# A change to a kernel

A Trainium2 kernel in Tile for eight cores. Each change is traced through the code before it is run; then its result is given, and at the end why.

## The inputs

From the reference program:

~~~python
D_MODEL = 1024
BATCH = 1
SEQ = 256
DEPTH = 1
D_RNN = 1024
RG_BLOCKS = 4
RG_BW = D_RNN // RG_BLOCKS
CONV_W = 4
RG_C = 8.0
N_HEADS = 16
N_KV = 4
HEAD_DIM = 64
HPG = N_HEADS // N_KV
CMP_LEN = 32
CMP_STRIDE = 16
CMP_HID = 256
SEL_LEN = 64
SEL_TOPN = 16
WINDOW = 512
Q_BLK = 64
D_FF = -(-8 * D_MODEL // (3 * 256)) * 256
EPS = 1e-6
FORCE_SCORE = 1e6
Q_W = N_HEADS * HEAD_DIM
KV_W = N_KV * HEAD_DIM
IN_SPLITS = (D_RNN, D_RNN, Q_W, KV_W, KV_W, KV_W, KV_W, KV_W, KV_W, 3 * N_HEADS, 2 * D_MODEL)
D_IN = sum(IN_SPLITS)
kernel_name = "hawk_nsa_parallel_gated_hybrid"
_drawn_inputs = setup_float32
def setup_float32(seed: int = 0) -> dict:
    key = jax.random.key(0)
    ks = jax.random.split(key, 32)
    f32 = jnp.float32
    L = DEPTH
    def nrm(k, shape, fan_in):
        return jax.random.normal(k, shape, f32) * (fan_in ** -0.5)
    a0 = jax.random.uniform(ks[8], (L, D_RNN), f32, 0.9, 0.999)
    return {
        "x": jax.random.normal(ks[0], (BATCH, SEQ, D_MODEL), f32),
        "norm1": 1.0 + 0.02 * jax.random.normal(ks[1], (L, D_MODEL), f32),
        "w_in": nrm(ks[2], (L, D_MODEL, D_IN), D_MODEL),
        "conv_w": nrm(ks[3], (L, CONV_W, D_RNN), CONV_W),
        "conv_b": 0.01 * jax.random.normal(ks[4], (L, D_RNN), f32),
        "rg_wa": nrm(ks[5], (L, RG_BLOCKS, RG_BW, RG_BW), RG_BW),
        "rg_ba": 0.01 * jax.random.normal(ks[6], (L, D_RNN), f32),
        "rg_wi": nrm(ks[7], (L, RG_BLOCKS, RG_BW, RG_BW), RG_BW),
        "rg_bi": 0.01 * jax.random.normal(ks[9], (L, D_RNN), f32),
        "rg_lambda": jnp.log(a0) - jnp.log1p(-a0),
        "q_norm": 1.0 + 0.02 * jax.random.normal(ks[10], (L, HEAD_DIM), f32),
        "k_norm": 1.0 + 0.02 * jax.random.normal(ks[11], (L, 3, HEAD_DIM), f32),
        "cmp_pos_k": 0.02 * jax.random.normal(ks[12], (L, CMP_LEN, HEAD_DIM), f32),
        "cmp_pos_v": 0.02 * jax.random.normal(ks[13], (L, CMP_LEN, HEAD_DIM), f32),
        "cmp_k_w1": nrm(ks[14], (L, CMP_LEN * HEAD_DIM, CMP_HID), CMP_LEN * HEAD_DIM),
        "cmp_k_w2": nrm(ks[15], (L, CMP_HID, HEAD_DIM), CMP_HID),
        "cmp_v_w1": nrm(ks[16], (L, CMP_LEN * HEAD_DIM, CMP_HID), CMP_LEN * HEAD_DIM),
        "cmp_v_w2": nrm(ks[17], (L, CMP_HID, HEAD_DIM), CMP_HID),
        "w_rg_out": nrm(ks[18], (L, D_RNN, D_MODEL), D_RNN),
        "w_nsa_out": nrm(ks[19], (L, Q_W, D_MODEL), Q_W),
        "w_o": nrm(ks[20], (L, D_MODEL, D_MODEL), D_MODEL),
        "norm2": 1.0 + 0.02 * jax.random.normal(ks[21], (L, D_MODEL), f32),
        "w_gate": nrm(ks[22], (L, D_MODEL, D_FF), D_MODEL),
        "w_up": nrm(ks[23], (L, D_MODEL, D_FF), D_MODEL),
        "w_down": nrm(ks[24], (L, D_FF, D_MODEL), D_FF),
    }
def setup_float32(seed=0):
    import zlib
    import numpy as np
    out = dict(_drawn_inputs(seed))
    spreads = {}
    factors = {'norm1': 6.776,
     'conv_b': 7.174,
     'rg_ba': 38.505,
     'rg_bi': 34.521,
     'q_norm': 8.0,
     'k_norm': 8.0,
     'cmp_pos_k': 41.208,
     'cmp_pos_v': 64.0,
     'norm2': 13.037}
    for name, (base, spread) in spreads.items():
        noise = np.random.default_rng([zlib.crc32(name.encode()), seed]).standard_normal(out[name].shape)
        drawn = base * np.exp(spread * noise) if base else spread * noise
        out[name] = __import__('jax').numpy.asarray(drawn.astype(out[name].dtype))
    for name, factor in factors.items():
        out[name] = (out[name] * factor).astype(out[name].dtype)
    return out
def setup_inputs():
    return {k: jnp.asarray(v).astype(jnp.bfloat16) for k, v in setup_float32(0).items()}
~~~

## The kernel

This version passes the check below. Parts that the changes do not touch are left out, as marked.

~~~python
import contextlib
import concourse.bass as bass
from concourse import mybir
from concourse.masks import make_identity
F32 = mybir.dt.float32
BF = mybir.dt.bfloat16
ALU = mybir.AluOpType
ACTF = mybir.ActivationFunctionType
AX = mybir.AxisListType
C8 = ("core_a", "core_b", "hbm")
C4 = ("core_a", "core_b")
GROUPS = [list(range(8))]
def input_shard_spec():
    return {
        "conv_w": (None, None, C4),
        "conv_b": (None, C4),
        "rg_wa": (None, C4, None, "hbm"),
        "rg_wi": (None, C4, None, "hbm"),
        "rg_ba": (None, C8),
        "rg_bi": (None, C8),
        "rg_lambda": (None, C8),
        "w_rg_out": (None, C8, None),
# ... lines 23 to 27 left out
def kernel(tc, ins, outs):
    nc = tc.nc
    V, S, G, T, SP = nc.vector, nc.scalar, nc.gpsimd, nc.tensor, nc.sync
# ... lines 31 to 41 left out
    ):
        def ps(shape, dt=F32, name="p", tag="a"):
            pool = {"a": pool_a, "s": pool_s, "r": pool_r, "c": pool_c}[tag]
            return pool.tile(shape, dt, name=name, tag=tag)
        order = contextlib.ExitStack()
        order.enter_context(tc.manual_schedule())
        xin = act.tile([128, 2, 1024], BF, name="xin")
        prow1 = cst.tile([8, 128], BF, name="prow1")
        prowA = cst.tile([12, 128], BF, name="prowA")
        prowB = cst.tile([36, 128], BF, name="prowB")
        prow2 = cst.tile([8, 128], BF, name="prow2")
        lamc = cst.tile([128, 1], BF, name="lamc")
        SP.dma_start(out=xin[:, 0], in_=x[0, 0:128])
        S.dma_start(out=xin[:, 1], in_=x[0, 128:256])
        S.dma_start(out=prow1[:], in_=ins["norm1"][0].rearrange("(k p) -> k p", p=128))
        S.dma_start(out=lamc[:], in_=ins["rg_lambda"][0].rearrange("(p o) -> p o", o=1))
        sp_pid = SP.snap(SP.partition_id())
        sp_grp = SP.snap(sp_pid // 2)
        ident = cst.tile([128, 128], BF, name="ident")
        make_identity(nc, ident[:])
        one1 = cst.tile([128, 2], F32, name="one1")
        V.memset(one1[:], 1.0)
        V.memset(prowB[:], 0.0)
        ones = cst.tile([128, 128], BF, name="ones")
        V.memset(ones[:], 1.0)
        wz = cst.tile([128, 512], BF, name="wz")
        V.memset(wz[:], 0.0)
        def preload(func, after, name):
            d = cst.tile([128, 1], F32, name=name)
            S.activation(out=d[:], in_=after, func=func, scale=0.0, bias=1.0)
        def warm(n, tag="r"):
            p = ps([128, 512], name="pwarm", tag=tag)
            for _ in range(n):
                T.matmul(p[:], lhsT=ones[:], rhs=wz[:], start=True, stop=True)
# ... lines 76 to 84 left out
        w_q = wts.tile([128, 8, 128], BF, name="w_q")
        w_nat = wts.tile([128, 8, 304], BF, name="w_nat")
        w_rx = wts.tile([128, 8, 256], BF, name="w_rx")
        w_ry = wts.tile([128, 8, 128], BF, name="w_ry")
        w_kv = wts.tile([128, 8, 3, 64], BF, name="w_kv")
        w_mg = wts.tile([128, 8, 2, 128], BF, name="w_mg")
        KV0 = 3072
        w_c1 = wts.tile([128, 2, 16, 256], BF, name="w_c1")
        w_c2 = wts.tile([128, 2, 2, 64], BF, name="w_c2")
        w_a = wts.tile([128, 2, 2, 128], BF, name="w_a")
        w_ro = wts.tile([128, 1024], BF, name="w_ro")
        w_no = wts.tile([128, 1024], BF, name="w_no")
        SP.dma_start(out=w_q[:], in_=wi[:, :, bass.ds(sp_pid * 128 + 2048, 128)])
        SP.dma_start(out=w_rx[:], in_=wi[:, :, bass.ds(sp_grp * 256, 256)])
        SP.dma_start(out=w_a[:, 0], in_=ins["rg_wa"][0, 0].rearrange("(k p) n -> p k n", p=128))
        SP.dma_start(out=w_a[:, 1], in_=ins["rg_wi"][0, 0].rearrange("(k p) n -> p k n", p=128))
        for dst, src in ((0, 2), (1, 4), (2, 3), (3, 5)):
            SP.dma_start(out=w_nat[:, :, dst * 64:(dst + 1) * 64],
                         in_=wi[:, :, bass.ds(sp_grp * 64 + (KV0 + src * 256), 64)])
        SP.dma_start(out=w_nat[:, :, 256:304], in_=wi[:, :, 4608:4656])
        for m in range(2):
            SP.dma_start(out=w_kv[:, :, m, :], in_=wi[:, :, bass.ds(sp_grp * 64 + (KV0 + m * 256), 64)])
        SP.dma_start(out=w_c1[:, 0], in_=ins["cmp_k_w1"][0].rearrange("(j p) h -> p j h", p=128))
        SP.dma_start(out=w_c2[:, 0], in_=ins["cmp_k_w2"][0].rearrange("(j p) h -> p j h", p=128))
        SP.dma_start(out=w_ry[:], in_=wi[:, :, bass.ds(sp_pid * 128 + 1024, 128)])
        SP.dma_start(out=w_c1[:, 1], in_=ins["cmp_v_w1"][0].rearrange("(j p) h -> p j h", p=128))
        SP.dma_start(out=w_c2[:, 1], in_=ins["cmp_v_w2"][0].rearrange("(j p) h -> p j h", p=128))
        SP.dma_start(out=w_mg[:, :, 0, :], in_=wi[:, :, bass.ds(sp_pid * 128 + 4656, 128)])
        SP.dma_start(out=w_ro[:], in_=ins["w_rg_out"][0])
        SP.dma_start(out=w_mg[:, :, 1, :], in_=wi[:, :, bass.ds(sp_pid * 128 + 5680, 128)])
        SP.dma_start(out=w_no[:], in_=ins["w_nsa_out"][0])
        xown = act.tile([128, 1024], BF, name="xown")
        V.memset(xown[:], 0.0)
        SP.dma_start(out=xown[0:32, :], in_=x[0, bass.ds(sp_pid * 32, 32), :])
        w_o = wts.tile([128, 8, 1024], BF, name="w_o")
        SP.dma_start(out=w_o[:, 0:4], in_=ins["w_o"][0, 0:512].rearrange("(k p) n -> p k n", p=128))
        SP.dma_start(out=w_o[:, 4:8], in_=ins["w_o"][0, 512:1024].rearrange("(k p) n -> p k n", p=128))
        w_g = wts.tile([128, 8, 352], BF, name="w_g")
        SP.dma_start(out=w_g[:], in_=ins["w_gate"][0].rearrange("(k p) n -> p k n", p=128))
        w_u = wts.tile([128, 8, 352], BF, name="w_u")
        SP.dma_start(out=w_u[:], in_=ins["w_up"][0].rearrange("(k p) n -> p k n", p=128))
        w_d = wts.tile([128, 3, 1024], BF, name="w_d")
        SP.dma_start(out=w_d[:, 0:2, :], in_=ins["w_down"][0, 0:256].rearrange("(k p) n -> p k n", p=128))
        SP.dma_start(out=w_d[0:96, 2, :], in_=ins["w_down"][0, 256:352])
        mhalf = cst.tile([128, 8], F32, name="mhalf")
        V.memset(mhalf[:], -0.5)
        qz = act.tile([128, 4, 256], BF, name="qz")
        V.memset(qz[:], 0.0)
        perm = cst.tile([128, 128], BF, name="perm")
        V.tensor_copy(perm[:, 0:64], ident[:, 64:128])
        V.tensor_copy(perm[:, 64:128], ident[:, 0:64])
        bones = cst.tile([128, 2], BF, name="bones")
        V.memset(bones[:], 0.0)
        V.memset(bones[0:64, 0:1], 1.0)
        V.memset(bones[64:128, 1:2], 1.0)
        mask = cst.tile([128, 128], BF, name="mask")
# ... lines 141 to 143 left out
        zx = act.tile([128, 2, 260], BF, name="zx")
        V.memset(zx[:, :, 0:3], 0.0)
        cb = ps([128, 512], name="cb", tag="c")
        warm(4)
        par1 = cst.tile([128, 8], F32, name="par1")
        ssx = act.tile([128, 2], F32, name="ssx")
        sq = tmp.tile([128, 1024], BF, name="sq")
        S.activation(out=sq[:], in_=xin[:, 0, :], func=ACTF.Square, accum_out=ssx[:, 0:1])
        pTs = [ps([128, 2, 256], BF, name="pT", tag=t) for t in "sssr"]
        def x_trans(i):
            for k in range(8):
                T.transpose(pTs[k // 2][:, k % 2, i * 128:(i + 1) * 128], xin[:, i, k * 128:(k + 1) * 128], ident[:])
        def pT(k):
            return pTs[k // 2][:, k % 2, :]
# ... lines 158 to 161 left out
        sq = tmp.tile([128, 1024], BF, name="sq")
        V.tensor_tensor_reduce(out=sq[:], in0=xin[:, 1, :], in1=xin[:, 1, :], scale=1.0, scalar=0.0,
                               op0=ALU.mult, op1=ALU.add, accum_out=ssx[:, 1:2])
        V.tensor_copy(par1[:], pps1[:])
        V.tensor_scalar(out=ssx[:], in0=ssx[:], scalar1=1.0 / 1024, scalar2=1e-6, op0=ALU.mult, op1=ALU.add)
        rsx = act.tile([128, 2], F32, name="rsx")
        G.tensor_tensor(out=rsx[:], in0=ssx[:], in1=mhalf[:, 0:2], op=ALU.pow)
        eqk = act.tile([128, 2], F32, name="eqk")
        V.tensor_scalar(out=eqk[:], in0=ssx[:], scalar1=1e-6, scalar2=None, op0=ALU.mult)
        hT = act.tile([128, 8, 256], BF, name="hT")
        def projT(w, name, tag="a"):
            p = ps([128, 256], name=name, tag=tag)
            for k in range(8):
                T.matmul(p[:], lhsT=w(k), rhs=hT[:, k, :], start=(k == 0), stop=(k == 7))
            return p
        sp = cst.tile([128, 1], F32, name="sp")
        S.activation(out=sp[:], in_=lamc[:], func=ACTF.Softplus, scale=-1.0)
# ... lines 179 to 184 left out
        sp4 = cst.tile([128, 2], F32, name="sp4")
        hrs = act.tile([128, 2], F32, name="hrs")
        dg = act.tile([128, 2, 2, 128], BF, name="dg")
        Rb = act.tile([128, 256], F32, name="Rb")
        parA = cst.tile([128, 12], F32, name="parA")
        parB = cst.tile([128, 36], F32, name="parB")
        gk = cst.tile([128, 2], F32, name="gk")
        hb = cst.tile([128, 2], F32, name="hb")
        cdiag = cst.tile([128, 8, 128], BF, name="cdiag")
        ident2 = cst.tile([128, 32], BF, name="ident2")
        g2h = cst.tile([128, 8], F32, name="g2h")
        cmask = cst.tile([128, 2, 15], BF, name="cmask")
        cval = cst.tile([128, 2], F32, name="cval")
        gtv = act.tile([128, 2, 2], F32, name="gtv")
        posb = cst.tile([128, 32], BF, name="posb")
        kcT = act.tile([128, 15], BF, name="kcT")
        vc = act.tile([128, 64], BF, name="vc")
        pcT = act.tile([128, 4, 128], BF, name="pcT")
        pcn = act.tile([128, 4, 16], BF, name="pcn")
        blk = act.tile([128, 2, 16, 15], BF, name="blk")
        G.affine_select(out=mask[:], in_=mask[:], compare_op=ALU.is_ge, fill=-1e30, base=0,
                        pattern=[[-1, 128]], channel_multiplier=1)
        pA, pB, pR = cb[:, 208:220], cb[:, 220:256], cb[:, 256:512]
        def params_a():
            T.matmul(pA, lhsT=prowA[:], rhs=ident[0:12, 0:12], start=True, stop=True)
            V.tensor_copy(parA[:], pA)
            V.tensor_scalar(out=sp4[:, 0:1], in0=sp[:], scalar1=4.0, scalar2=None, op0=ALU.mult)
            V.tensor_scalar(out=sp4[:, 1:2], in0=sp[:], scalar1=-4.0, scalar2=None, op0=ALU.mult)
            V.tensor_scalar(out=hb[:], in0=parA[:, 10:12], scalar1=0.5, scalar2=None, op0=ALU.mult)
        def params_b():
            T.matmul(pB, lhsT=prowB[:], rhs=ident[0:36, 0:36], start=True, stop=True)
            T.matmul(cb[:, 200:208], lhsT=prow2[:], rhs=ident[0:8, 0:8], start=True, stop=True)
        def params_b2():
            V.tensor_copy(parB[:], pB)
            V.tensor_copy(posb[:], pB[:, 4:36])
            V.tensor_scalar(out=g2h[:], in0=cb[:, 200:208], scalar1=0.5, scalar2=None, op0=ALU.mult)
            V.tensor_scalar(out=gk[:, 0:1], in0=parB[:, 0:1], scalar1=parB[:, 1:2], scalar2=0.125, op0=ALU.mult, op1=ALU.mult)
            V.tensor_scalar(out=gk[:, 1:2], in0=parB[:, 0:1], scalar1=parB[:, 2:3], scalar2=0.125, op0=ALU.mult, op1=ALU.mult)
        def diag_r():
            for i in range(2):
                V.tensor_scalar(out=dg[:, 0, i, :], in0=ident[:], scalar1=rsx[:, i:i + 1], scalar2=None, op0=ALU.mult)
            for i in range(2):
                V.scalar_tensor_tensor(out=dg[:, 1, i, :], in0=ident[:], scalar=rsx[:, i:i + 1], in1=dg[:, 0, i, :],
                                       op0=ALU.mult, op1=ALU.subtract)
        def bcast_r():
            for l in range(2):
                T.matmul(pR, lhsT=ones[:], rhs=dg[:, l].rearrange("p a b -> p (a b)"), start=(l == 0), stop=(l == 1))
            S.copy(Rb[:], pR)
        qsq = act.tile([128, 256], BF, name="qsq")
        def q_ev():
            V.tensor_copy(qz[0:64, 0, :], pq[0:64, :])
            V.tensor_copy(qz[64:128, 3, :], pq[64:128, :])
        rq = act.tile([128, 2, 2], F32, name="rq")
        rq0 = act.tile([128, 4], F32, name="rq0")
        pqss = []
        def q_swap():
            pqs = ps([128, 256], name="pqs", tag="s")
            T.matmul(pqs[:], lhsT=perm[:], rhs=qz[:, 0, :], start=True, stop=False)
            T.matmul(pqs[:], lhsT=perm[:], rhs=qz[:, 3, :], start=False, stop=True)
            pqss.append(pqs)
        def q_rms():
            prq = ps([128, 4], name="prq", tag="s")
            for i in range(2):
                T.matmul(prq[:, 2 * i:2 * i + 2], lhsT=qsq[:, i * 128:(i + 1) * 128], rhs=bones[:], start=True, stop=True)
            for i in range(2):
                V.tensor_scalar(out=rq0[:, 2 * i:2 * i + 2], in0=prq[:, 2 * i:2 * i + 2], scalar1=1.0 / 64,
                                scalar2=eqk[:, i:i + 1], op0=ALU.mult, op1=ALU.add)
        kT = act.tile([128, 256], BF, name="kT")
        vN = act.tile([128, 2, 128], BF, name="vN")
        gth = act.tile([128, 2, 48], F32, name="gth")
        ssk = act.tile([128, 4], F32, name="ssk")
        rk = act.tile([128, 4], F32, name="rk")
        gt = act.tile([128, 2, 3, 2], F32, name="gt")
        pns = []
        def nat(i):
            p = ps([128, 304], name="pnat", tag="s")
            for k in range(8):
                T.matmul(p[:], lhsT=hT[:, k, i * 128:(i + 1) * 128], rhs=w_nat[:, k, :], start=(k == 0), stop=(k == 7))
            pns.append(p)
        def nat_ev(i):
            p = pns[i]
            kk = tmp.tile([128, 128], F32, name="kk")
            V.tensor_copy(kk[:], p[:, 0:128])
            for a in range(2):
                sk = tmp.tile([128, 64], BF, name="sk")
                V.tensor_tensor_reduce(out=sk[:], in0=kk[:, a * 64:(a + 1) * 64], in1=kk[:, a * 64:(a + 1) * 64], scale=1.0, scalar=0.0,
                                       op0=ALU.mult, op1=ALU.add, accum_out=ssk[:, 2 * i + a:2 * i + a + 1])
            kks.append(kk)
            V.tensor_scalar(out=ssk[:, 2 * i:2 * i + 2], in0=ssk[:, 2 * i:2 * i + 2], scalar1=1.0 / 64,
# ... lines 274 to 276 left out
        def nat_g(i):
            S.activation(out=gth[:, i, :], in_=pns[i][:, 256:304], func=ACTF.Tanh, scale=hrs[:, i:i + 1])
            if i == 1:
                S.activation(out=vN[:, i, :], in_=pns[i][:, 128:256], func=ACTF.Copy, scale=rsx[:, i:i + 1])
        kks = []
        kns = []
        def k_norm(i):
            kn = tmp.tile([128, 128], BF, name="kn")
            for a in range(2):
                V.tensor_scalar(out=kn[:, a * 64:(a + 1) * 64], in0=kks[i][:, a * 64:(a + 1) * 64],
                                scalar1=rk[:, 2 * i + a:2 * i + a + 1], scalar2=None, op0=ALU.mult)
            kns.append(kn)
        def k_trans():
            pk = ps([128, 256], BF, name="pk", tag="s")
            for i in range(2):
                T.transpose(pk[:, i * 128:(i + 1) * 128], kns[i][:], ident[:])
            V.tensor_scalar(out=kT[:], in0=pk[:], scalar1=gk[:, 0:1], scalar2=None, op0=ALU.mult)
        def gates():
            for i in range(2):
                V.tensor_scalar(out=gt[:, i], in0=gth[:, i, :].rearrange("p (b h) -> p b h", b=3)[:, :, bass.ds(v_pid * 2, 2)],
                                scalar1=0.5, scalar2=0.5, op0=ALU.mult, op1=ALU.add)
        sums = act.tile([128, 2, 4], F32, name="sums")
        mx = act.tile([128, 2, 4], F32, name="mx")
        nb = act.tile([128, 2, 4], F32, name="nb")
        P0 = act.tile([128, 4, 128], BF, name="P0")
        P1 = act.tile([128, 4, 256], BF, name="P1")
        rs = act.tile([128, 2, 4], F32, name="rs")
        PT0 = act.tile([128, 4, 128], BF, name="PT0")
        PT1 = act.tile([128, 4, 2, 128], BF, name="PT1")
        sps = []
        def scores0():
            s0 = ps([128, 4, 128], name="s0", tag="s")
            sps.append(s0)
            for c in range(4):
                T.matmul(s0[:, c, :], lhsT=qz[:, c, 0:128], rhs=kT[:, 0:128], start=True, stop=False)
                T.matmul(s0[:, c, :], lhsT=ident[:], rhs=mask[:], start=False, stop=True)
        def scores1(h):
            s = ps([128, 2, 256], name="s1", tag="s")
            sps.append(s)
            for a in range(2):
                T.matmul(s[:, a, :], lhsT=qz[:, 2 * h + a, 128:256], rhs=kT[:], start=True, stop=False)
                T.matmul(s[:, a, 128:256], lhsT=ident[:], rhs=mask[:], start=False, stop=True)
        def smax(i, h):
            V.reduce_max(out=mx[:, i, 2 * h:2 * h + (4 if i == 0 else 2)], in_=sps[i + h][:], axis=AX.X)
            if i == 0:
                V.scalar_tensor_tensor(out=nb[:, 0].rearrange("p (h a) -> p h a", h=2), in0=mx[:, 0].rearrange("p (h a) -> p h a", h=2),
                                       scalar=-1.0, in1=rq[:, 0, :].unsqueeze(2).to_broadcast([128, 2, 2]), op0=ALU.mult, op1=ALU.mult)
            else:
                V.tensor_scalar(out=nb[:, 1, 2 * h:2 * h + 2], in0=mx[:, 1, 2 * h:2 * h + 2], scalar1=rq[:, 1, h:h + 1],
                                scalar2=-1.0, op0=ALU.mult, op1=ALU.mult)
        def sexp(i, c):
            h, a = c // 2, c % 2
            src = sps[0][:, c, :] if i == 0 else sps[1 + h][:, a, :]
            dst = P0[:, c, :] if i == 0 else P1[:, c, :]
            S.activation(out=dst, in_=src, func=ACTF.Exp, scale=rq[:, i, h:h + 1], bias=nb[:, i, c:c + 1],
                         accum_out=sums[:, i, c:c + 1])
        def prs(i, h):
            hs_ = (0, 1) if i == 0 else (h,)
            c0, c1 = 2 * hs_[0], 2 * hs_[-1] + 2
            V.reciprocal(rs[:, i, c0:c1], sums[:, i, c0:c1])
            V.tensor_tensor(out=rs[:, i, c0:c1].rearrange("p (h a) -> p h a", a=2), in0=rs[:, i, c0:c1].rearrange("p (h a) -> p h a", a=2),
                            in1=gt[:, i, 1:3, hs_[0]:hs_[-1] + 1].rearrange("p a h -> p h a"), op=ALU.mult)
        def pscale(i, cs, E):
            P = P0 if i == 0 else P1
            for c in cs:
                E.tensor_scalar(out=P[:, c, :], in0=P[:, c, :], scalar1=rs[:, i, c:c + 1], scalar2=None, op0=ALU.mult)
        pts = {}
        def ptrans(i, h):
            if i == 0:
                pt = ps([128, 4, 128], BF, name="pt0", tag="s")
                for c in range(4):
                    T.transpose(pt[:, c, :], P0[:, c, :], ident[:])
            else:
                pt = ps([128, 2, 2, 128], BF, name="pt1", tag="s")
                for a in range(2):
                    for b in range(2):
                        T.transpose(pt[:, a, b, :], P1[:, 2 * h + a, b * 128:(b + 1) * 128], ident[:])
            pts[i, h] = pt
        def ptev(i, h, E):
            dst = PT0[:] if i == 0 else PT1[:, 2 * h:2 * h + 2]
            (E.copy if E is S else E.tensor_copy)(dst, pts[i, h][:])
        xr = act.tile([128, 2, 256], BF, name="xr")
        thg = act.tile([128, 2, 256], F32, name="thg")
        av = act.tile([128, 256], F32, name="av")
        tl = act.tile([128, 256], F32, name="tl")
        a2 = act.tile([128, 256], F32, name="a2")
        m2 = act.tile([128, 256], F32, name="m2")
        u = act.tile([128, 256], F32, name="u")
        hs = act.tile([128, 256], F32, name="hs")
        zy = act.tile([128, 256], F32, name="zy")
        y2 = act.tile([128, 256], F32, name="y2")
        ua = act.tile([128, 256], BF, name="ua")
        rxs = []
        def rg_x(hf):
            p = projT(lambda k: w_rx[:, k, hf * 128:(hf + 1) * 128], "prx", tag="ar"[hf])
            rxs.append(p)
        def rg_zx(hf):
            p = rxs[hf]
            V.tensor_tensor(out=zx[:, hf, 3:259], in0=p[:], in1=Rb[:], op=ALU.mult)
        def rg_conv(hf):
            pc = ps([128, 256], name="pc", tag="ra"[hf])
            for j in range(4):
                T.matmul(pc[:], lhsT=cdiag[:, 2 * j + hf, :], rhs=zx[:, hf, j:j + 256], start=(j == 0), stop=(j == 3))
            V.tensor_scalar(out=xr[:, hf, :], in0=pc[:], scalar1=parA[:, 8 + hf:9 + hf], scalar2=None, op0=ALU.add)
        def rg_gate(m):
            p = ps([128, 256], name="pg", tag="r")
            for k in range(2):
                T.matmul(p[:], lhsT=w_a[:, m, k, :], rhs=xr[:, k, :], start=(k == 0), stop=(k == 1))
            S.activation(out=thg[:, m, :], in_=p[:], func=ACTF.Tanh, scale=0.5, bias=hb[:, m:m + 1])
        def rg_a1():
            S.activation(out=av[:], in_=thg[:, 0, :], func=ACTF.Exp, scale=sp4[:, 1:2], bias=sp4[:, 1:2])
            S.activation(out=tl[:], in_=thg[:, 0, :], func=ACTF.Tanh, scale=sp4[:, 0:1], bias=sp4[:, 0:1])
        def rg_a2():
            V.tensor_tensor(out=a2[:], in0=av[:], in1=av[:], op=ALU.mult)
        def rg_a3():
            V.scalar_tensor_tensor(out=m2[:], in0=a2[:], scalar=1.0, in1=tl[:], op0=ALU.add, op1=ALU.mult)
        def rg_ui():
            V.scalar_tensor_tensor(out=u[:], in0=thg[:, 1, :], scalar=1.0,
                                   in1=xr[:, bass.ds(v_half, 1), :].rearrange("p o t -> p (o t)"), op0=ALU.add, op1=ALU.mult)
        def rg_sqrt():
            S.activation(out=m2[:], in_=m2[:], func=ACTF.Sqrt)
            preload(ACTF.Exp, m2[:, 1:2], "dm2")
        def rg_scan():
            G.memset(m2[:, 0:1], 1.0)
            G.tensor_tensor(out=u[:], in0=u[:], in1=m2[:], op=ALU.mult)
        def rg_hs():
            V.tensor_tensor_scan(out=hs[:], data0=av[:], data1=u[:], initial=0.0, op0=ALU.mult, op1=ALU.add)
        SQC = 0.044715 ** 0.5
        GC = 0.7978845608028654
        def rg_y():
            p = projT(lambda k: w_ry[:, k, :], "pry", tag="r")
            rxs.append(p)
        def rg_y1():
            V.tensor_tensor(out=zy[:], in0=rxs[2][:], in1=Rb[:], op=ALU.mult)
            S.activation(out=y2[:], in_=zy[:], func=ACTF.Square, scale=SQC)
        def rg_y1b():
            V.scalar_tensor_tensor(out=y2[:], in0=y2[:], scalar=1.0, in1=zy[:], op0=ALU.add, op1=ALU.mult)
        def rg_y2():
            S.activation(out=y2[:], in_=y2[:], func=ACTF.Tanh, scale=GC)
        def rg_y3():
            V.scalar_tensor_tensor(out=zy[:], in0=y2[:], scalar=1.0, in1=zy[:], op0=ALU.add, op1=ALU.mult)
        def rg_u():
            V.scalar_tensor_tensor(out=ua[:], in0=zy[:], scalar=0.25, in1=hs[:], op0=ALU.mult, op1=ALU.mult)
        def out_proj(w, act_in, dst, tags):
            for n2 in range(4):
                p = ps([128, 2, 256], name="po", tag=tags[n2])
                for n in range(2):
                    T.matmul(p[:, n, :], lhsT=w[:, (2 * n2 + n) * 128:(2 * n2 + n + 1) * 128], rhs=act_in, start=True, stop=True)
                if n2 % 2 == 0:
                    V.tensor_copy(dst[:, 2 * n2:2 * n2 + 2, :], p[:])
                else:
                    S.copy(dst[:, 2 * n2:2 * n2 + 2, :], p[:])
        ya = act.tile([128, 8, 256], BF, name="ya")
        ya_r = act.tile([128, 8, 8, 32], BF, name="ya_r")
        yb = act.tile([128, 8, 256], BF, name="yb")
        yb_r = act.tile([128, 8, 8, 32], BF, name="yb_r")
# ... lines 433 to 435 left out
        sc = cb[:, 256:316].rearrange("p (a b c) -> p a b c", a=2, b=2)
        hid2 = act.tile([128, 2, 2, 15], F32, name="hid2")
        hidb = act.tile([128, 2, 2, 15], BF, name="hidb")
        kcs = act.tile([128, 64], BF, name="kcs")
        kch = act.tile([128, 64], F32, name="kch")
        kcn = act.tile([128, 64], BF, name="kcn")
        ssc = act.tile([128, 2], F32, name="ssc")
        e4 = act.tile([128, 4, 15], F32, name="e4")
        st4 = act.tile([128, 4], F32, name="st4")
        st5 = act.tile([128, 4], F32, name="st5")
        def strided(ap, hf):
            a0 = ap[:, hf:hf + 1]
            return bass.AP(a0.tensor, a0.offset, [list(a0.ap[0]), [2, 16], [16, 15]])
        cps = []
        def cmp_z(m):
            p = projT(lambda k: w_kv[:, k, m:m + 2].rearrange("p a b -> p (a b)"), "pkc")
            cps.append(p)
        def cmp_blk(m):
            for hf in range(2):
                p = cps[(m + hf) % 2]
                r = slice(64 * hf, 64 * hf + 64)
                V.tensor_tensor(out=blk[r, m], in0=strided(p[r, :], hf), in1=strided(Rb[r, :], hf), op=ALU.mult)
        def cmp_pos(m):
            if m == 1:
                hps.append(ps([128, 2, 15], name="hidv", tag="r"))
            for c in range(2):
                for j in range(16):
                    T.matmul(hps[m][:, c, :], lhsT=w_c1[:, m, j, c * 128:(c + 1) * 128],
                             rhs=posb[:, 16 * m + j:16 * m + j + 1].to_broadcast([128, 15]), start=(c == 0 and j == 0), stop=False)
        def cmp_hid(m):
            for c in range(2):
                for j in range(16):
                    T.matmul(hps[m][:, c, :], lhsT=w_c1[:, m, j, c * 128:(c + 1) * 128], rhs=blk[:, m, j, :],
                             start=False, stop=(c == 1 and j == 15))
        def cmp_g1(m):
            S.activation(out=hid2[:, m], in_=hps[m][:] if m else hps[m], func=ACTF.Square, scale=SQC)
        def cmp_g2(m):
            V.scalar_tensor_tensor(out=hid2[:, m], in0=hid2[:, m], scalar=1.0, in1=hps[m][:] if m else hps[m], op0=ALU.add, op1=ALU.mult)
        def cmp_g3(m):
            S.activation(out=hid2[:, m], in_=hid2[:, m], func=ACTF.Tanh, scale=GC)
        def cmp_g4(m):
            V.scalar_tensor_tensor(out=hidb[:, m], in0=hid2[:, m], scalar=1.0, in1=hps[m][:] if m else hps[m], op0=ALU.add, op1=ALU.mult)
        def cmp_w2(m):
            dst = pc2[0:15, :] if m == 0 else ps([128, 64], name="pvc", tag="r")[0:15, :]
            for c in range(2):
                T.matmul(dst, lhsT=hidb[:, m, c, :], rhs=w_c2[:, m, c, :], start=(c == 0), stop=(c == 1))
            if m == 1:
                vcs.append(dst)
        vcs = []
        def cmp_vc():
            V.tensor_scalar(out=vc[0:15, :], in0=vcs[0], scalar1=0.5, scalar2=None, op0=ALU.mult)
        def cmp_kn():
            V.tensor_scalar(out=kch[0:15, :], in0=pc2[0:15, :], scalar1=0.5, scalar2=None, op0=ALU.mult)
            V.tensor_tensor_reduce(out=kcs[0:15, :], in0=kch[0:15, :], in1=kch[0:15, :], scale=1.0, scalar=0.0,
                                   op0=ALU.mult, op1=ALU.add, accum_out=ssc[0:15, 0:1])
            V.tensor_scalar(out=ssc[0:15, 0:1], in0=ssc[0:15, 0:1], scalar1=1.0 / 64, scalar2=1e-6, op0=ALU.mult, op1=ALU.add)
            G.tensor_tensor(out=ssc[0:15, 1:2], in0=ssc[0:15, 0:1], in1=mhalf[0:15, 0:1], op=ALU.pow)
        def cmp_kn2():
            V.tensor_scalar(out=kcn[0:15, :], in0=kch[0:15, :], scalar1=ssc[0:15, 1:2], scalar2=None, op0=ALU.mult)
        def cmp_s():
            T.matmul(pkt, lhsT=kcn[0:15, :], rhs=ident[0:15, 0:15], start=True, stop=True)
        def cmp_s2():
            V.tensor_scalar(out=kcT[0:64, :], in0=pkt, scalar1=gk[0:64, 1:2], scalar2=None, op0=ALU.mult)
            for i in range(2):
                for h in range(2):
                    T.matmul(sc[:, i, h, :], lhsT=qz[:, 2 * h, i * 128:(i + 1) * 128], rhs=kcT[:], start=True, stop=False)
                    T.matmul(sc[:, i, h, :], lhsT=ident[:], rhs=cmask[:, i, :], start=False, stop=True)
        def cmp_sm():
            V.reduce_max(out=st4[:], in_=sc.rearrange("p a b c -> p (a b) c"), axis=AX.X)
            V.scalar_tensor_tensor(out=st4[:], in0=st4[:], scalar=-1.0, in1=rq[:].rearrange("p a b -> p (a b)"),
                                   op0=ALU.mult, op1=ALU.mult)
        def cmp_e():
            for i in range(2):
                for h in range(2):
                    S.activation(out=e4[:, 2 * i + h, :], in_=sc[:, i, h, :], func=ACTF.Exp, scale=rq[:, i, h:h + 1],
                                 bias=st4[:, 2 * i + h:2 * i + h + 1], accum_out=st5[:, 2 * i + h:2 * i + h + 1])
        def cmp_sm2():
            V.tensor_tensor(out=gtv[:], in0=gt[:, :, 0, :], in1=cval[:].unsqueeze(2).to_broadcast([128, 2, 2]), op=ALU.mult)
            V.reciprocal(st5[:], st5[:])
            V.tensor_tensor(out=st5[:], in0=st5[:], in1=gtv[:].rearrange("p i h -> p (i h)"), op=ALU.mult)
            V.tensor_tensor(out=pcn[:, :, 0:15], in0=e4[:], in1=st5[:].unsqueeze(2).to_broadcast([128, 4, 15]), op=ALU.mult)
        def cmp_pt():
            pct = ps([16, 4, 128], name="pct", tag="s")
            for c in range(4):
                T.matmul(pct[:, c, :], lhsT=pcn[:, c, :], rhs=ident[:], start=True, stop=True)
            S.copy(pcT[0:16], pct[:])
        oT = act.tile([128, 256], BF, name="oT")
        ovs = []
        def pv_main():
            po = ps([128, 2, 128], name="pov")
            ovs.append(po)
            for h in range(2):
                r = slice(64 * h, 64 * h + 64)
                for a in range(2):
                    T.matmul(po[r, 0, :], lhsT=vN[:, 0, a * 64:(a + 1) * 64], rhs=PT0[:, 2 * h + a, :], start=(a == 0), stop=False)
                T.matmul(po[r, 0, :], lhsT=vc[:], rhs=pcT[:, h, :], start=False, stop=True)
                for a in range(2):
                    for b in range(2):
                        T.matmul(po[r, 1, :], lhsT=vN[:, b, a * 64:(a + 1) * 64], rhs=PT1[:, 2 * h + a, b, :],
                                 start=(a == 0 and b == 0), stop=False)
                T.matmul(po[r, 1, :], lhsT=vc[:], rhs=pcT[:, 2 + h, :], start=False, stop=True)
            V.tensor_copy(oT[:], po[:].rearrange("p a b -> p (a b)"))
        mgz = act.tile([128, 2, 256], F32, name="mgz")
        mgt = act.tile([128, 2, 256], BF, name="mgt")
        mg_r = act.tile([128, 8, 2, 32], BF, name="mg_r")
        def mg(m):
            pmgs.append(projT(lambda k: w_mg[:, k, m, :], "pmg"))
        pmgs = []
        def mg_ev(m):
            V.tensor_tensor(out=mgz[:, m, :], in0=pmgs[m][:], in1=Rb[:], op=ALU.mult)
            S.activation(out=mgt[:, m, :], in_=mgz[:, m, :], func=ACTF.Tanh, scale=0.5)
        h2r = act.tile([128, 8, 8, 32], BF, name="h2r")
        Rn = act.tile([128, 8, 32], F32, name="Rn")
        x1c = act.tile([128, 8, 32], BF, name="x1c")
        yd_r = [act.tile([128, 8, 128], BF, name=f"yd_r{i}") for i in range(2)]
        fr = [act.tile([128, 8, 128], BF, name=f"fr{i}") for i in range(2)]
        dsts = [ya_r, mg_r, yb_r, h2r, Rn, x1c, *yd_r, *fr]
        cc = stack.enter_context(tc.collective(replica_groups=GROUPS, shared_outs=[d[:] for d in dsts], sems=len(dsts)))
        def xchg(dst, src, **pat):
            sem = cc.sems[[d is dst for d in dsts].index(True)]
            inc = cc.remote_dma_broadcast_einops(dst[:], src, remote_sem=sem, **pat)
            cc.wait_inc(sem, inc, acquire=[dst[:]])
        S.activation(out=qsq[:], in_=pq[:], func=ACTF.Square)
# ... lines 559 to 601 left out
        V.tensor_scalar(out=hrs[:], in0=rsx[:], scalar1=0.5, scalar2=None, op0=ALU.mult)
# ... lines 603 to 621 left out
        cmp_blk(0)
        cmp_pos(0)
        rg_scan()
        smax(0, 0)
# ... lines 626 to 631 left out
        cmp_g1(0)
        cmp_g2(0)
        sexp(0, 2)
        cmp_g3(0)
        sexp(0, 3)
        scores1(1)
        smax(1, 0)
        cmp_g4(0)
        cmp_w2(0)
        sexp(1, 0)
        sexp(1, 1)
        cmp_kn()
        prs(0, 0)
        pscale(0, (0, 1, 2, 3), G)
        smax(1, 1)
        rg_y()
        cmp_kn2()
        cmp_s()
        sexp(1, 2)
        sexp(1, 3)
        cmp_s2()
        cmp_pos(1)
        cmp_hid(1)
        prs(1, 0)
        pscale(1, (0, 1), V)
        ptrans(1, 0)
        cmp_sm()
        cmp_e()
        rg_y1()
        cmp_g1(1)
        ptrans(0, 0)
        ptev(0, 0, S)
        prs(1, 1)
        pscale(1, (2, 3), V)
        ptrans(1, 1)
        cmp_g2(1)
        cmp_g3(1)
        cmp_sm2()
        cmp_pt()
        ptev(1, 0, V)
        cmp_g4(1)
        cmp_w2(1)
        rg_y1b()
        rg_y2()
        ptev(1, 1, S)
        cmp_vc()
        pv_main()
        mg(0)
        rg_hs()
        rg_y3()
        rg_u()
        mg_ev(0)
        out_proj(w_no, oT[:], yb, "rsrs")
        xchg(yb_r, yb[:].rearrange("p n (s t) -> p n s t", s=8), rearrange="R p n S t -> S p R n t")
        out_proj(w_ro, ua[:], ya, "rrss")
        xchg(ya_r, ya[:].rearrange("p n (s t) -> p n s t", s=8), rearrange="R p n S t -> S p R n t")
        mg(1)
        mg_ev(1)
        xchg(mg_r, mgt[:].rearrange("p m (s t) -> p m s t", s=8), rearrange="R p m S t -> S p R m t")
        def sum8(src, tag):
            p = ps([128, 256], name="psum8", tag=tag)
            for r in range(8):
                T.matmul(p[:], lhsT=ident[:], rhs=src[:, r].rearrange("p a b -> p (a b)"), start=(r == 0), stop=(r == 7))
            return p
        preload(ACTF.Sqrt, mgt[:, 1, 255:256], "dm3")
        order.close()
        order.enter_context(tc.manual_schedule(engines={mybir.EngineType.PE}))
        t1 = act.tile([128, 8, 32], F32, name="t1")
        t2 = act.tile([128, 8, 32], F32, name="t2")
        tT = act.tile([128, 8, 32], BF, name="tT")
        p = sum8(ya_r, "a")
        V.scalar_tensor_tensor(out=t1[:], in0=mg_r[:, :, 0, :], scalar=1.0, in1=p[:].rearrange("p (a b) -> p a b", a=8),
                               op0=ALU.add, op1=ALU.mult)
        px1 = ps([128, 8, 32], name="px1", tag="s")
        warm(5)
        p = sum8(yb_r, "a")
        V.scalar_tensor_tensor(out=t2[:], in0=mg_r[:, :, 1, :], scalar=1.0, in1=p[:].rearrange("p (a b) -> p a b", a=8),
                               op0=ALU.add, op1=ALU.mult)
        V.tensor_tensor(out=tT[:], in0=t1[:], in1=t2[:], op=ALU.add)
        warm(3)
        for n in range(8):
            T.matmul(px1[:, n, :], lhsT=xown[:, n * 128:(n + 1) * 128], rhs=ident2[:], start=True, stop=False)
            for k in range(8):
                T.matmul(px1[:, n, :], lhsT=w_o[:, k, n * 128:(n + 1) * 128], rhs=tT[:, k, :], start=False, stop=(k == 7))
        warm(4)
        h2 = act.tile([128, 8, 32], BF, name="h2")
        V.tensor_tensor(out=h2[:], in0=px1[:], in1=g2h[:].unsqueeze(2).to_broadcast([128, 8, 32]), op=ALU.mult)
        xchg(h2r, h2[:], repeat="R p k t -> S p k R t")
        x1q = act.tile([128, 8, 32], BF, name="x1q")
        S.activation(out=x1q[:], in_=px1[:], func=ACTF.Square, scale=0.5)
        pn2 = ps([128, 32], name="pn2", tag="a")
        for k in range(8):
            T.matmul(pn2[:], lhsT=ones[:], rhs=x1q[:, k, :], start=(k == 0), stop=(k == 7))
        warm(8)
        r2 = act.tile([128, 2, 32], F32, name="r2")
        V.tensor_scalar(out=r2[:, 0, :], in0=pn2[:], scalar1=1.0 / 1024, scalar2=1e-6, op0=ALU.mult, op1=ALU.add)
        S.activation(out=r2[:, 0, :], in_=r2[:, 0, :], func=ACTF.Sqrt)
        preload(ACTF.Silu, r2[:, 0, 0:1], "dm4")
        V.reciprocal(r2[:, 1, :], r2[:, 0, :])
        xchg(Rn, r2[:, 1, :], repeat="R p t -> S p R t")
        x1b = act.tile([128, 8, 32], BF, name="x1b")
        V.tensor_scalar(out=x1b[:], in0=px1[:], scalar1=0.5, scalar2=None, op0=ALU.mult)
        xchg(x1c, x1b[:], rearrange="R p S t -> S p R t")
        ff = act.tile([128, 3, 256], BF, name="ff")
        Rf = Rn[:].rearrange("p a b -> p (a b)")
        for f in range(3):
            m = 128 if f < 2 else 96
            pg = ps([128, 256], name="pgt", tag="a")
            pu = ps([128, 256], name="put", tag="r")
            for w, pp in ((w_g, pg), (w_u, pu)):
                for k in range(8):
                    T.matmul(pp[0:m, :], lhsT=w[:, k, f * 128:f * 128 + m], rhs=h2r[:, k].rearrange("p a b -> p (a b)"),
                             start=(k == 0), stop=(k == 7))
            sg = tmp.tile([128, 256], F32, name="sg")
            su = tmp.tile([128, 256], F32, name="su")
            V.tensor_tensor(out=sg[0:m, :], in0=pg[0:m, :], in1=Rf[0:m, :], op=ALU.mult)
            S.activation(out=sg[0:m, :], in_=sg[0:m, :], func=ACTF.Silu)
            V.tensor_tensor(out=su[0:m, :], in0=sg[0:m, :], in1=Rf[0:m, :], op=ALU.mult)
            V.tensor_tensor(out=ff[0:m, f, :], in0=su[0:m, :], in1=pu[0:m, :], op=ALU.mult)
        yd = [act.tile([128, 1024], BF, name=f"yd{i}") for i in range(2)]
        fo = [act.tile([128, 128], BF, name=f"fo{i}") for i in range(2)]
        pdn = [[ps([128, 512], name="pdn", tag=t) for t in tt] for tt in ("ss", "sc")]
        def down(i, n, fs):
            for f in fs:
                m = 128 if f < 2 else 96
                T.matmul(pdn[i][n][:], lhsT=ff[0:m, f, i * 128:(i + 1) * 128], rhs=w_d[0:m, f, n * 512:(n + 1) * 512],
                         start=(f == 0), stop=(f == 2))
# ... lines 759 to 778 left out
~~~

## The check

Each version is built for the chip and then run in the instruction-level simulator with its race detector on. The run must end, and the outputs must be finite and agree with the reference within bounds. A version can fail by a data race, a semaphore race, a deadlock, NaN or inf, wrong values, a read of memory that it has not written, or a refusal by the build. The simulator fills memory that was never written with NaN and refuses most reads of bytes that still belong to an earlier tile. Tile gives a tile its slot at its first write; tiles of one tag take their slots in the order in which the code first writes them, while other ready work may be reordered; a deadlock over slots is found when the kernel is built.

## Change 1, to the kernel above

~~~diff
--- before.py
+++ after.py
@@ -116,16 +116,13 @@
         xown = act.tile([128, 1024], BF, name="xown")
         V.memset(xown[:], 0.0)
         SP.dma_start(out=xown[0:32, :], in_=x[0, bass.ds(sp_pid * 32, 32), :])
-        w_o = wts.tile([128, 8, 1024], BF, name="w_o")
-        SP.dma_start(out=w_o[:, 0:4], in_=ins["w_o"][0, 0:512].rearrange("(k p) n -> p k n", p=128))
-        SP.dma_start(out=w_o[:, 4:8], in_=ins["w_o"][0, 512:1024].rearrange("(k p) n -> p k n", p=128))
+        w_o1 = wts.tile([128, 6, 1024], BF, name="w_o1")
+        w_o2 = wts.tile([128, 2, 1024], BF, name="w_o2")
+        for k in (0, 3):
+            SP.dma_start(out=w_o1[:, k:k + 3], in_=ins["w_o"][0, k * 128:k * 128 + 384].rearrange("(k p) n -> p k n", p=128))
         w_g = wts.tile([128, 8, 352], BF, name="w_g")
-        SP.dma_start(out=w_g[:], in_=ins["w_gate"][0].rearrange("(k p) n -> p k n", p=128))
         w_u = wts.tile([128, 8, 352], BF, name="w_u")
-        SP.dma_start(out=w_u[:], in_=ins["w_up"][0].rearrange("(k p) n -> p k n", p=128))
         w_d = wts.tile([128, 3, 1024], BF, name="w_d")
-        SP.dma_start(out=w_d[:, 0:2, :], in_=ins["w_down"][0, 0:256].rearrange("(k p) n -> p k n", p=128))
-        SP.dma_start(out=w_d[0:96, 2, :], in_=ins["w_down"][0, 256:352])
         mhalf = cst.tile([128, 8], F32, name="mhalf")
         V.memset(mhalf[:], -0.5)
         qz = act.tile([128, 4, 256], BF, name="qz")
@@ -213,13 +210,14 @@
             V.tensor_scalar(out=hb[:], in0=parA[:, 10:12], scalar1=0.5, scalar2=None, op0=ALU.mult)
         def params_b():
             T.matmul(pB, lhsT=prowB[:], rhs=ident[0:36, 0:36], start=True, stop=True)
-            T.matmul(cb[:, 200:208], lhsT=prow2[:], rhs=ident[0:8, 0:8], start=True, stop=True)
         def params_b2():
             V.tensor_copy(parB[:], pB)
             V.tensor_copy(posb[:], pB[:, 4:36])
-            V.tensor_scalar(out=g2h[:], in0=cb[:, 200:208], scalar1=0.5, scalar2=None, op0=ALU.mult)
             V.tensor_scalar(out=gk[:, 0:1], in0=parB[:, 0:1], scalar1=parB[:, 1:2], scalar2=0.125, op0=ALU.mult, op1=ALU.mult)
             V.tensor_scalar(out=gk[:, 1:2], in0=parB[:, 0:1], scalar1=parB[:, 2:3], scalar2=0.125, op0=ALU.mult, op1=ALU.mult)
+        def params_2():
+            T.matmul(cb[:, 200:208], lhsT=prow2[:], rhs=ident[0:8, 0:8], start=True, stop=True)
+            V.tensor_scalar(out=g2h[:], in0=cb[:, 200:208], scalar1=0.5, scalar2=None, op0=ALU.mult)
         def diag_r():
             for i in range(2):
                 V.tensor_scalar(out=dg[:, 0, i, :], in0=ident[:], scalar1=rsx[:, i:i + 1], scalar2=None, op0=ALU.mult)
@@ -295,6 +293,7 @@
             for i in range(2):
                 V.tensor_scalar(out=gt[:, i], in0=gth[:, i, :].rearrange("p (b h) -> p b h", b=3)[:, :, bass.ds(v_pid * 2, 2)],
                                 scalar1=0.5, scalar2=0.5, op0=ALU.mult, op1=ALU.add)
+            V.tensor_tensor(out=gtv[:], in0=gt[:, :, 0, :], in1=cval[:].unsqueeze(2).to_broadcast([128, 2, 2]), op=ALU.mult)
         sums = act.tile([128, 2, 4], F32, name="sums")
         mx = act.tile([128, 2, 4], F32, name="mx")
         nb = act.tile([128, 2, 4], F32, name="nb")
@@ -334,12 +333,11 @@
             hs_ = (0, 1) if i == 0 else (h,)
             c0, c1 = 2 * hs_[0], 2 * hs_[-1] + 2
             V.reciprocal(rs[:, i, c0:c1], sums[:, i, c0:c1])
-            V.tensor_tensor(out=rs[:, i, c0:c1].rearrange("p (h a) -> p h a", a=2), in0=rs[:, i, c0:c1].rearrange("p (h a) -> p h a", a=2),
-                            in1=gt[:, i, 1:3, hs_[0]:hs_[-1] + 1].rearrange("p a h -> p h a"), op=ALU.mult)
         def pscale(i, cs, E):
             P = P0 if i == 0 else P1
             for c in cs:
-                E.tensor_scalar(out=P[:, c, :], in0=P[:, c, :], scalar1=rs[:, i, c:c + 1], scalar2=None, op0=ALU.mult)
+                E.tensor_scalar(out=P[:, c, :], in0=P[:, c, :], scalar1=rs[:, i, c:c + 1],
+                                scalar2=gt[:, i, 1 + c % 2, c // 2:c // 2 + 1], op0=ALU.mult, op1=ALU.mult)
         pts = {}
         def ptrans(i, h):
             if i == 0:
@@ -500,25 +498,28 @@
                 for h in range(2):
                     T.matmul(sc[:, i, h, :], lhsT=qz[:, 2 * h, i * 128:(i + 1) * 128], rhs=kcT[:], start=True, stop=False)
                     T.matmul(sc[:, i, h, :], lhsT=ident[:], rhs=cmask[:, i, :], start=False, stop=True)
-        def cmp_sm():
-            V.reduce_max(out=st4[:], in_=sc.rearrange("p a b c -> p (a b) c"), axis=AX.X)
-            V.scalar_tensor_tensor(out=st4[:], in0=st4[:], scalar=-1.0, in1=rq[:].rearrange("p a b -> p (a b)"),
-                                   op0=ALU.mult, op1=ALU.mult)
-        def cmp_e():
-            for i in range(2):
-                for h in range(2):
-                    S.activation(out=e4[:, 2 * i + h, :], in_=sc[:, i, h, :], func=ACTF.Exp, scale=rq[:, i, h:h + 1],
-                                 bias=st4[:, 2 * i + h:2 * i + h + 1], accum_out=st5[:, 2 * i + h:2 * i + h + 1])
-        def cmp_sm2():
-            V.tensor_tensor(out=gtv[:], in0=gt[:, :, 0, :], in1=cval[:].unsqueeze(2).to_broadcast([128, 2, 2]), op=ALU.mult)
+        def bc15(a):
+            return a.unsqueeze(2).to_broadcast([128, 4, 15])
+        def cmp_m1():
+            V.tensor_tensor(out=e4[:], in0=sc.rearrange("p a b c -> p (a b) c"), in1=bc15(rq[:].rearrange("p a b -> p (a b)")), op=ALU.mult)
+        def cmp_m2():
+            V.reduce_max(out=st4[:], in_=e4[:], axis=AX.X)
+        def cmp_m3():
+            V.tensor_tensor(out=e4[:], in0=e4[:], in1=bc15(st4[:]), op=ALU.subtract)
+            S.activation(out=e4[:], in_=e4[:], func=ACTF.Exp)
+        def cmp_m4():
+            V.reduce_sum(out=st5[:], in_=e4[:], axis=AX.X)
+        def cmp_m5():
+            V.tensor_tensor(out=e4[:], in0=e4[:], in1=bc15(gtv[:].rearrange("p i h -> p (i h)")), op=ALU.mult)
             V.reciprocal(st5[:], st5[:])
-            V.tensor_tensor(out=st5[:], in0=st5[:], in1=gtv[:].rearrange("p i h -> p (i h)"), op=ALU.mult)
-            V.tensor_tensor(out=pcn[:, :, 0:15], in0=e4[:], in1=st5[:].unsqueeze(2).to_broadcast([128, 4, 15]), op=ALU.mult)
+        def cmp_m6():
+            V.tensor_tensor(out=pcn[:, :, 0:15], in0=e4[:], in1=bc15(st5[:]), op=ALU.mult)
         def cmp_pt():
             pct = ps([16, 4, 128], name="pct", tag="s")
             for c in range(4):
                 T.matmul(pct[:, c, :], lhsT=pcn[:, c, :], rhs=ident[:], start=True, stop=True)
-            S.copy(pcT[0:16], pct[:])
+            V.tensor_copy(pcT[0:16, 0:2], pct[:, 0:2])
+            S.copy(pcT[0:16, 2:4], pct[:, 2:4])
         oT = act.tile([128, 256], BF, name="oT")
         ovs = []
         def pv_main():
@@ -640,54 +641,63 @@
         cmp_w2(0)
         sexp(1, 0)
         sexp(1, 1)
+        params_2()
         cmp_kn()
         prs(0, 0)
         pscale(0, (0, 1, 2, 3), G)
         smax(1, 1)
         rg_y()
+        cmp_pos(1)
         cmp_kn2()
         cmp_s()
         sexp(1, 2)
         sexp(1, 3)
+        rg_y1()
         cmp_s2()
-        cmp_pos(1)
+        prs(1, 0)
         cmp_hid(1)
-        prs(1, 0)
-        pscale(1, (0, 1), V)
+        cmp_m1()
+        pscale(1, (0,), V)
+        cmp_m2()
+        pscale(1, (1,), V)
+        cmp_m3()
         ptrans(1, 0)
-        cmp_sm()
-        cmp_e()
-        rg_y1()
+        prs(1, 1)
+        rg_y1b()
+        cmp_m4()
+        pscale(1, (2,), V)
+        cmp_m5()
+        pscale(1, (3,), V)
+        cmp_m6()
+        ptrans(1, 1)
+        ptrans(0, 0)
         cmp_g1(1)
-        ptrans(0, 0)
+        cmp_g2(1)
         ptev(0, 0, S)
-        prs(1, 1)
-        pscale(1, (2, 3), V)
-        ptrans(1, 1)
-        cmp_g2(1)
+        ptev(1, 0, V)
+        cmp_pt()
         cmp_g3(1)
-        cmp_sm2()
-        cmp_pt()
-        ptev(1, 0, V)
         cmp_g4(1)
         cmp_w2(1)
-        rg_y1b()
-        rg_y2()
         ptev(1, 1, S)
         cmp_vc()
+        rg_y2()
+        rg_hs()
         pv_main()
-        mg(0)
-        rg_hs()
         rg_y3()
         rg_u()
-        mg_ev(0)
         out_proj(w_no, oT[:], yb, "rsrs")
         xchg(yb_r, yb[:].rearrange("p n (s t) -> p n s t", s=8), rearrange="R p n S t -> S p R n t")
+        mg(0)
+        mg_ev(0)
         out_proj(w_ro, ua[:], ya, "rrss")
         xchg(ya_r, ya[:].rearrange("p n (s t) -> p n s t", s=8), rearrange="R p n S t -> S p R n t")
         mg(1)
         mg_ev(1)
         xchg(mg_r, mgt[:].rearrange("p m (s t) -> p m s t", s=8), rearrange="R p m S t -> S p R m t")
+        S.copy(w_o2[0:1, 0, 0:1], ya[0:1, 7, 255:256])
+        SP.dma_start(out=w_o2[:], in_=ins["w_o"][0, 768:1024].rearrange("(k p) n -> p k n", p=128))
+        SP.dma_start(out=w_g[:], in_=ins["w_gate"][0].rearrange("(k p) n -> p k n", p=128))
         def sum8(src, tag):
             p = ps([128, 256], name="psum8", tag=tag)
             for r in range(8):
@@ -703,20 +713,26 @@
         V.scalar_tensor_tensor(out=t1[:], in0=mg_r[:, :, 0, :], scalar=1.0, in1=p[:].rearrange("p (a b) -> p a b", a=8),
                                op0=ALU.add, op1=ALU.mult)
         px1 = ps([128, 8, 32], name="px1", tag="s")
+        for n in range(8):
+            T.matmul(px1[:, n, :], lhsT=xown[:, n * 128:(n + 1) * 128], rhs=ident2[:], start=(n == 0), stop=False)
         warm(5)
         p = sum8(yb_r, "a")
         V.scalar_tensor_tensor(out=t2[:], in0=mg_r[:, :, 1, :], scalar=1.0, in1=p[:].rearrange("p (a b) -> p a b", a=8),
                                op0=ALU.add, op1=ALU.mult)
         V.tensor_tensor(out=tT[:], in0=t1[:], in1=t2[:], op=ALU.add)
         warm(3)
-        for n in range(8):
-            T.matmul(px1[:, n, :], lhsT=xown[:, n * 128:(n + 1) * 128], rhs=ident2[:], start=True, stop=False)
-            for k in range(8):
-                T.matmul(px1[:, n, :], lhsT=w_o[:, k, n * 128:(n + 1) * 128], rhs=tT[:, k, :], start=False, stop=(k == 7))
+        for k in range(8):
+            w = w_o1[:, k] if k < 6 else w_o2[:, k - 6]
+            for n in range(8):
+                T.matmul(px1[:, n, :], lhsT=w[:, n * 128:(n + 1) * 128], rhs=tT[:, k, :], start=False, stop=(k == 7 and n == 7))
         warm(4)
         h2 = act.tile([128, 8, 32], BF, name="h2")
         V.tensor_tensor(out=h2[:], in0=px1[:], in1=g2h[:].unsqueeze(2).to_broadcast([128, 8, 32]), op=ALU.mult)
         xchg(h2r, h2[:], repeat="R p k t -> S p k R t")
+        S.copy(w_u[0:1, 0, 0:1], h2[0:1, 7, 31:32])
+        SP.dma_start(out=w_u[:], in_=ins["w_up"][0].rearrange("(k p) n -> p k n", p=128))
+        SP.dma_start(out=w_d[:, 0:2, :], in_=ins["w_down"][0, 0:256].rearrange("(k p) n -> p k n", p=128))
+        SP.dma_start(out=w_d[0:96, 2, :], in_=ins["w_down"][0, 256:352])
         x1q = act.tile([128, 8, 32], BF, name="x1q")
         S.activation(out=x1q[:], in_=px1[:], func=ACTF.Square, scale=0.5)
         pn2 = ps([128, 32], name="pn2", tag="a")
~~~

### Trace

1. Hunks in the diff's order.
 - `w_o` becomes `w_o1` (6 slabs) and `w_o2` (2 slabs); the DMAs of `w_o2`, `w_g`, `w_u`, `w_d` leave the early SP stream.
 - `params_2` takes the `prow2` matmul into `cb[:, 200:208]` and the `g2h` write.
 - `gates` gains the `gtv` product of `gt` and `cval`.
 - `prs` loses the gate product; `pscale` gains `scalar2` from `gt`.
 - `cmp_sm`, `cmp_e`, `cmp_sm2` become `cmp_m1` to `cmp_m6` on `e4`, `st4`, `st5`; `cmp_pt` evacuates half on V, half on S.
 - The call list is reordered: tags "s", "r", "a".
 - Late loads of `w_o2` and `w_g` follow a one-element `S.copy`.
 - `px1`: the eight `xown` matmuls move up with `start=(n == 0)`; the loop becomes k outside, n inside.
 - `w_u` and `w_d` load after another one-element copy from `h2`.

2. Weight indices. For k=0, rows 0:384 land in `w_o1[:, 0:3]`; for k=3, rows 384:768 land in `w_o1[:, 3:6]`; rows 768:1024 land in `w_o2`. The use is `w_o1[:, k] if k < 6 else w_o2[:, k - 6]`, so k=0, 5, 6, 7 read slabs 0, 5, then 0 and 1 of `w_o2`, which hold rows 0, 640, 768, 896. The bytes total 6·2048 + 2·2048 = 16 KiB per partition, as with the old 8 slabs, so no space grows.

3. Are the late loads ordered? `S.copy(w_o2[0:1, 0, 0:1], ya[0:1, 7, 255:256])` writes one element, and the DMA overwrites all of `w_o2`: a write after a write that Tile orders across S and SP. `ya[:, 7]` was written in `out_proj` by n2=3. Its other reader is the exchange, and two reads do not conflict. SP then blocks on S, whose copy follows `mg_ev(1)`; nothing before that needs SP's later loads. `w_g` is first read in the feed-forward loop, after its DMA. `w_u` likewise: h2, copy, DMA, loop. `w_d[0:96, 2]` is read with m=96. The h2 copy needs only `px1` and `g2h`, so it waits for nothing that waits for this load. The operands are [1,1] in SBUF on both sides. All ordered.

4. `params_2`: does its `start=True` damage something in `cb`? The Trainium skill's PSUM page says such a matmul clears written bits, not data, over the whole 2 KiB bank in the quadrants it writes. So only an open group would be lost. Before it in PE order, `cmp_hid(0)` has ended its group (`stop=(c == 1 and j == 15)`) and `cmp_w2(0)` has ended with `stop=(c == 1)`. The next group in `cb` is `cmp_s`, which starts afresh. `cmp_pos(1)` opens a group in `hidv`, a tag "r" tile in another bank. Could columns 200:208 overlap `pc2`, which `cmp_kn` reads afterwards? The placement of `hps[0]`, `pc2` and `pkt` is in lines left out (433 to 435). The printed columns fix only 200:512, so that stays unresolved and is not counted as a fault. `g2h` is read much later at `h2`.

5. `gates` and `gtv`. The operands are [128,2,2], `gt[:, :, 0, :]` times `cval` broadcast: the same expression as before. Is `cval` written before `gates` runs? Both the writer of `cval` and the call of `gates` are in omitted lines; no printed line settles the order. `cmp_m5` reads `gtv` well after.

6. Gates in `pscale`. Old: `rs` at c=2h+a was multiplied by `gt[:, i, 1 + a, h]`. New: `scalar2=gt[:, i, 1 + c % 2, c // 2:c // 2 + 1]`. For c=0: (1,0); c=1: (2,0); c=2: (1,1); c=3: (2,1). These agree. Both scalars are [128,1] fp32, which meets the Trainium skill's rule that two pointer scalars share a dtype. The G calls for i=0 touch only SBUF, so the ban on GpSimd in PSUM is kept. `prs(1, 0)` precedes `pscale(1, (0,))`, and `prs(1, 1)` precedes `(2,)` and `(3,)`.

7. Compressed softmax. `cmp_m1`: `e4 = sc * rq`, one PSUM input, index 2i+h on both sides. `cmp_m2` takes the maximum, `cmp_m3` subtracts and exponentiates, `cmp_m4` sums into fp32 `st5`, `cmp_m5` multiplies by `gtv` and inverts `st5`, `cmp_m6` writes `pcn[:, :, 0:15]`. The result is exp(s·rq − max)·gtv/sum, as before. What of a fully masked row? The maximum is subtracted, so the largest exp is 1, the sum is at least 1 and at most 15, and `cval` decides the rest: finite. A partly masked row gives exp of about −1e30, which is 0. Column 15 of `pcn` is untouched by either form.

8. `cmp_pt`: V reads `pct[:, 0:2]` and S reads `pct[:, 2:4]`, the same bank. Could they collide? Two engines reading one bank and quadrant at once raise the collision error, but Tile serializes any same-bank pair of two engines within a tensor. The halves of `pcT[0:16]` cover c=0..3, and `pv_main` reads them afterwards.

9. Slots. `pTs` holds three "s" tiles together, so at least three slots exist. The sequence is s0, s1(0), s1(1), pt(1,0), pt(1,1), pt0, pct. pt(1,0) follows the last read of s0 in `sexp(0, 3)`; pt(1,1) follows `sexp(1, 1)`; pt0 follows `sexp(1, 3)`. pct is the fourth after pt(1,0): `ptev(0, 0, S)` and `ptev(1, 0, V)` both stand before `cmp_pt`, so a slot is free. The "s" tiles of `out_proj` come after `ptev(1, 1, S)` and the `pct` copies.
 Tag "r": pry, hidv, pvc, in the old order. pry is released by `rg_y1`, now before `cmp_w2(1)`. With even a single slot, `cmp_pos(1)` would wait for `rg_y1`, and V reaches that after `cmp_kn2` without a later PE result. Tag "a": pov, then both pmg, with `oT` copied first. No wait points forward.

10. Moved calls. `rg_y1b` on V needs the Square on S, which follows `sexp(1, 3)` and needs only `zy`. `rg_y2` follows `rg_y1b`, and `rg_y3` and `rg_u` follow `rg_y2` and `rg_hs`. `rg_hs` needs `u` from the earlier G work. `mg(0)` and `mg_ev(0)` precede the mg exchange, and the exchange order stays yb, ya, mg. `cmp_hid(1)` still follows `cmp_pos(1)`.

11. `px1`: n=0 starts, clearing the bits of its bank in all four quadrants (M=128). Columns 0:32 are written. n=1 to 7 without start find clear bits and overwrite 32:64 up to 224:256. Does anything start in that bank before the k loop? `warm` uses tag "r" and `sum8` tag "a": other banks. Then k=0..7 with `start=False` adds to set bits, and the last matmul k=7, n=7 stops. Each n receives one xown term and eight products, the same sum. The V and S reads follow the last matmul by dependency.

12. Weighing. The riskiest visible access is the set of start-less `xown` writes into `px1`; it closes through `start=(n == 0)` with the bank private to the tile. The split `pct` read closes through Tile's bank serialization. What stays open is the column overlap of `pc2` with 200:208 and the order of `cval` against `gates`, both undecided by printed lines. No fault is established, so the expectation is that the version passes.

Verdict before the run: it passes the check (chance of passing: 83 in 100).

### Result

The version passed the check.

## Why change 1 passed

A near version deadlocked:

~~~text
concourse.bass_interp.DeadlockException: Deadlock detected!
Tile pct_768 (needed by I-769, InstMatmult from kernel.py::520) is waiting for a slot of tag 's' of pool 'pb' (bufs=3); all of that tag's slots are held by pt0_761, pt1_744, pt1_756.
If the tiles on a line above must be live at the same time, raise bufs= for their tag or give some of them another tag.
Core 0, ins I-770, InstMatmult from kernel.py::520 deadlocked waiting for instruction I-769, InstMatmult from kernel.py::520 to start in instruction I-770
Core 0, ins I-771, InstMatmult from kernel.py::520 deadlocked waiting for instruction I-770, InstMatmult from kernel.py::520 to start in instruction I-771
[cut]
~~~

From that version to this one:

~~~diff
--- before.py
+++ after.py
@@ -333,11 +333,10 @@
             hs_ = (0, 1) if i == 0 else (h,)
             c0, c1 = 2 * hs_[0], 2 * hs_[-1] + 2
-            V.tensor_tensor(out=rs[:, i, c0:c1].rearrange("p (h a) -> p h a", a=2),
-                            in0=gt[:, i, 1:3, hs_[0]:hs_[-1] + 1].rearrange("p a h -> p h a"),
-                            in1=sums[:, i, c0:c1].rearrange("p (h a) -> p h a", a=2), op=ALU.divide)
+            V.reciprocal(rs[:, i, c0:c1], sums[:, i, c0:c1])
         def pscale(i, cs, E):
             P = P0 if i == 0 else P1
             for c in cs:
-                E.tensor_scalar(out=P[:, c, :], in0=P[:, c, :], scalar1=rs[:, i, c:c + 1], scalar2=None, op0=ALU.mult)
+                E.tensor_scalar(out=P[:, c, :], in0=P[:, c, :], scalar1=rs[:, i, c:c + 1],
+                                scalar2=gt[:, i, 1 + c % 2, c // 2:c // 2 + 1], op0=ALU.mult, op1=ALU.mult)
         pts = {}
         def ptrans(i, h):
@@ -512,5 +511,6 @@
             V.reduce_sum(out=st5[:], in_=e4[:], axis=AX.X)
         def cmp_m5():
-            V.tensor_tensor(out=st5[:], in0=gtv[:].rearrange("p i h -> p (i h)"), in1=st5[:], op=ALU.divide)
+            V.tensor_tensor(out=e4[:], in0=e4[:], in1=bc15(gtv[:].rearrange("p i h -> p (i h)")), op=ALU.mult)
+            V.reciprocal(st5[:], st5[:])
         def cmp_m6():
             V.tensor_tensor(out=pcn[:, :, 0:15], in0=e4[:], in1=bc15(st5[:]), op=ALU.mult)
@@ -674,7 +674,7 @@
         cmp_g1(1)
         cmp_g2(1)
-        cmp_pt()
         ptev(0, 0, S)
         ptev(1, 0, V)
+        cmp_pt()
         cmp_g3(1)
         cmp_g4(1)
~~~

The easiest place to break was the order of the evacuations and `cmp_pt()`. `pct` is a tag "s" tile, and the near version's message gives that tag `bufs=3`. In tag "s", `ptrans(1, 0)`, `ptrans(1, 1)` and `ptrans(0, 0)` write three tiles one after another, so all three slots are full before `pct` is first written. A slot comes back only after the tile's readers, and those are the `ptev` calls.

In the passing order `ptev(0, 0, S)` and `ptev(1, 0, V)` stand before `cmp_pt()`. For its slot, PE's first `pct` matmul therefore waits only for copies that stand on S and V ahead of the copies of `pct`.

The near version had `cmp_pt()` first. Its message names the result: `pct_768`, needed by I-769, waits for tag 's', held by `pt0_761`, `pt1_744`, `pt1_756`. `cmp_pt` also puts `V.tensor_copy` and `S.copy` of `pct` ahead of the `ptev` copies, and under `tc.manual_schedule()` V and S kept that order: had either run its `ptev` copy first, one of the three holders would have been released. So the copies that would free a slot sit behind copies that need the slot. The rule, that a slot frees only after its tile's last access, read or write, comes from Tile's slot rule; the message names the holders.

The other new risk, `px1` with `start=(n == 0)`, holds because the Trainium skill's PSUM page has a matmul without `first_mm` overwrite where the bit is clear, and the tile has its bank alone.

On a chip. No chip run of this version is shown, and a pass in the simulator leaves that open.

The trace in hindsight. The forecast was right. Step 9 decided it: "`ptev(0, 0, S)` and `ptev(1, 0, V)` both stand before `cmp_pt`" is the line order that the failure turns on. The diff's other two hunks replace `ALU.divide` with a reciprocal and a product, and touch no tile of tag "s". It inferred at least three slots from `pTs`, and the message gives `bufs=3`.

Step 9's "pct is the fourth after pt(1,0)" is false: `pt(1,1)`, `pt0`, `pct` make it the third after, so with three slots it is the first tile that needs a slot back from one of the three transposed tiles.

Steps 4 and 5 left two doubts on left-out lines, the columns of `pc2` and the writer of `cval`; the pass settles both for the simulator. Step 4's closed groups of `hps[0]` and step 7's masked rows also rested on left-out lines (`cmp_hid(0)`'s call, the fill of `cmask`).

To carry over. When calls are reordered under a manual schedule, list the tiles of each tag in order of first write against `bufs`, and check that the readers that free the reused slot stand earlier on their engines than anything that waits for the new tile.
